# A change to a kernel

A Trainium2 kernel in raw Bass. Each change is traced through the code before it is run; then its result is given, and at the end why.

## The inputs

From the reference program:

~~~python
D_MODEL = 1024
BATCH = 1
SEQ = 512
DEPTH = 2
GRID_W = 64
CTX_LEN = 256
EPS = 1e-6
CONV_K = 3
DN_HEADS = 4
DN_DK = 128
DN_DV = 128
DN_DIRS = 2
DN_CHUNK = 64
ATT_HEADS = 8
ATT_KV_HEADS = 2
ATT_HD = 64
ATT_GROUPS = ATT_HEADS // ATT_KV_HEADS
Q_BLOCK = 128
ROPE_THETA = 10000.0
ROPE_AXIS_DIM = ATT_HD // 2
SC_DIM = D_MODEL
D_FF = 2816
N_EVEN = (DEPTH + 1) // 2
N_ODD = DEPTH // 2
DN_K_W = DN_HEADS * DN_DK
DN_V_W = DN_HEADS * DN_DV
DN_SCAL_W = DN_DIRS * DN_HEADS
ATT_Q_W = ATT_HEADS * ATT_HD
ATT_KV_W = ATT_KV_HEADS * ATT_HD
OFF_DN_K = 0
OFF_DN_V = OFF_DN_K + DN_K_W
OFF_DN_ALPHA = OFF_DN_V + DN_V_W
OFF_DN_BETA = OFF_DN_ALPHA + DN_SCAL_W
OFF_ATT_K = OFF_DN_BETA + DN_SCAL_W
OFF_ATT_V = OFF_ATT_K + ATT_KV_W
KV_COLS = OFF_ATT_V + ATT_KV_W
QO_DN_Q = 0
QO_DN_G = QO_DN_Q + DN_K_W
QO_ATT_Q = QO_DN_G + DN_V_W
Q_COLS = QO_ATT_Q + ATT_Q_W
PROJ_COLS = KV_COLS + Q_COLS
MIX_W = DN_V_W + ATT_Q_W
kernel_name = 'hybrid_deltanet_gqa_shortconv_dit_trunk'
~~~

The reference program's inputs, by name, type and shape:

~~~text
x: float32 [1, 512, 1024]
c: float32 [1, 1024]
ctx: float32 [1, 256, 1024]
c_ctx: float32 [1024]
mod_w: float32 [2, 1024, 6144]
mod_b: float32 [2, 6144]
norm_mix_pre: float32 [2, 1024]
norm_mix_post: float32 [2, 1024]
norm_ffn_pre: float32 [2, 1024]
norm_ffn_post: float32 [2, 1024]
hyb_w_in: float32 [1, 1024, 2832]
hyb_w_out: float32 [1, 1024, 1024]
dn_conv_w: float32 [1, 3, 1536]
dn_a_log: float32 [1, 2, 4]
dn_dt_bias: float32 [1, 2, 4]
dn_out_norm: float32 [1, 128]
att_q_norm: float32 [1, 64]
att_k_norm: float32 [1, 64]
sc_w_in: float32 [1, 1024, 3072]
sc_conv_w: float32 [1, 3, 1024]
sc_w_out: float32 [1, 1024, 1024]
ffn_w_up: float32 [2, 1024, 5632]
ffn_conv_w: float32 [2, 3, 2816]
ffn_w_down: float32 [2, 2816, 1024]
~~~

## The kernel

This version passes the check below. Parts that the changes do not touch are left out, as marked.

~~~python
import numpy as np
from contextlib import ExitStack
import concourse.bass as bass
from concourse import mybir
F32 = mybir.dt.float32
F32R = mybir.dt.float32r
ALU = mybir.AluOpType
ACT = mybir.ActivationFunctionType
AX = mybir.AxisListType
P = 128
D_MODEL, SEQ, CTX = 1024, 512, 256
ALL = CTX + SEQ
EPS = 1e-6
KC = D_MODEL // P
D_FF = 2816
FC = D_FF // P
HEADS, DK = 4, 128
DIRS = 2
A_HEADS, A_KV, HD = 8, 2, 64
GRID_W, ROPE_THETA = 64, 10000.0
NT = ALL // P
# ... lines 22 to 26 left out
MODS = 6 * KC
C_ID, C_ONE, C_TRI, C_NEG, C_B32, C_M64, C_BLK = 0, 1, 2, 4, 5, 6, 8
NCONST = C_BLK + 1
V_MIXPRE, V_MIXPOST, V_FFNPRE, V_FFNPOST = 0, 16, 32, 48
# ... lines 31 to 34 left out
UW = 256
U_HYB, U_WOUT, U_UP0, U_DOWN0 = 0, 12, 16, 38
U_SCIN, U_SCOUT, U_UP1, U_DOWN1 = 50, 62, 66, 88
# ... lines 38 to 41 left out
def hybrid_trunk(nc, A, out):
    ctx = ExitStack()
    with ctx:
# ... lines 45 to 53 left out
        def view(tile, pat, **k):
            return tile[:, :].rearrange(pat, **k)
# ... lines 56 to 58 left out
        modv = view(place("modv", 2 * MODS * 2), "p (l m w) -> p l m w", l=2, w=2)
# ... lines 60 to 73 left out
        def region(name, cols, at, dt=F32):
            return place(name, cols, dt, R + int(at * K))
# ... lines 76 to 91 left out
        mraw_a = [place(f"mod_raw_a{i}", 16 * P, F32, a0) for i, a0 in
                  enumerate([ring_at + KC * UW * 4 * j for j in range(2, 6)] + [R + j * K for j in (32, 40, 96, 104)])]
        mod_row = region("mod_row", 16 * P, 88)
        mraw_c = [view(place(f"mod_raw_c{i}", KC * UW, F32, ring_at + KC * UW * 4 * i), "p (k n) -> p k n", n=UW)
# ... lines 96 to 103 stand in the diff
        xc = view(region("xc", KC * CTX, 73), "p (c t) -> p c t", t=CTX)
        kT = view(region("kT", HEADS * ALL, 0), "p (h t) -> p h t", t=ALL)
# ... lines 106 to 116 left out
        slot_at = [ring_at + KC * UW * 4 * i for i in range(MSLOTS)]
        oT = view(place("oT", HEADS * SEQ, F32, slot_at[2]), "p (h t) -> p h t", t=SEQ)
        S = [view(region(f"S{d}", HEADS * P, 65 + 2 * d), "p (h t) -> p h t", t=P) for d in range(2)]
# ... lines 120 to 150 left out
        def sem(name):
            if name not in sems:
                sems[name] = ctx.enter_context(nc.semaphore(name))
            return sems[name]
        def rep(eng, n, body, peel=0):
            for i in range(peel):
                body(i)
            if n - peel > 1:
                with eng.Fori(peel, n) as i:
                    body(i)
            elif n > peel:
                body(peel)
        def cnt(value):
            return max(value, 0) if isinstance(value, int) else value
        PAIRS = MODS - 8
        EARLY, LEVEL_PAIRS = 12, 8
# ... lines 167 to 190 stand in the diff
            return [j for j in range(EARLY) if j // 2 + 1 == u]
        def e_count(k, again):
# ... lines 193 to 206 left out
        rv = [view(t, "p (k n) -> p k n", n=UW) for t in raw]
        wh = [view(t, "p (k n) -> p k n", n=UW) for t in whi]
        wl = [view(t, "p (k n) -> p k n", n=UW) for t in wlo]
# ... lines 210 to 265 left out
        def _(sp):
# ... lines 267 to 269 left out
            sc_out = A["sc_w_out"][0].rearrange("(k p) n -> p k n", p=P)
# ... lines 271 to 275 left out
            def mod_source(j):
                layer, part = divmod(8 + j, MODS // 2)
                return A["mod_w"][layer].rearrange("(k p) n -> p k n", p=P)[:, :, part * UW:(part + 1) * UW]
            def load_early(j):
                if j == 0:
                    sp.wait_ge(sem("h"), 2 * KC)
                elif j >= 2:
                    sp.wait_ge(sem("mod_acc"), acc_c(j - 2))
                sp.dma_start(mraw_e[j % 2][:, :, :], mod_source(j)).then_inc(sem(f"mod_e{j % 2}"), 16)
            def load_mod_pair(j):
                s, users = slot_of(j), slot_users(j)
                if users and users[-1] >= LATE:
# ... lines 288 to 300 stand in the diff
                sp.wait_ge(sem("w_lo"), cnt(u - 1))
            for k in range(KC):
# ... lines 303 to 306 left out
            for u in range(2):
                sp.dma_start(rv[u][:, :, :], w_in[:, :, u * UW:(u + 1) * UW]).then_inc(sem(f"w_raw{u}"), 16)
# ... lines 309 to 311 left out
            for u in range(2, 12):
# ... lines 313 to 315 left out
                raw_free(u)
                if u < 4:
                    sp.dma_start(rv[s][:, :, :], w_in[:, :, u * UW:(u + 1) * UW]).then_inc(sem(f"w_raw{s}"), 16)
                elif u == 4:
                    sp.dma_start(rv[s][:, :, :], w_in[:, :, O_AK:O_AK + UW]).then_inc(sem(f"w_raw{s}"), 16)
                elif u == 5:
                    sp.dma_start(rv[s][:, :, 0:P], w_in[:, :, O_ALPHA:O_ALPHA + P]).then_inc(sem(f"w_raw{s}"), 16)
                elif u < 8:
                    sp.dma_start(rv[s][:, :, :], w_in[:, :, O_Q + (u - 6) * UW:O_Q + (u - 5) * UW]).then_inc(sem(f"w_raw{s}"), 16)
                elif u < 10:
                    sp.dma_start(rv[s][:, :, :], w_in[:, :, O_G + (u - 8) * UW:O_G + (u - 7) * UW]).then_inc(sem(f"w_raw{s}"), 16)
                else:
                    for r in range(2):
                        for a in range(2):
                            o, to = O_AQ + a * 4 * HD + (2 * (u - 10) + r) * HD, r * P + a * HD
                            sp.dma_start(rv[s][:, :, to:to + HD], w_in[:, :, o:o + HD]).then_inc(sem(f"w_raw{s}"), 16)
                for j in early_at(u - 2):
                    load_early(j)
            def load_wout(u):
                s, q = u % 2, u - U_WOUT
                raw_free(u)
                cols = slice(q * UW, (q + 1) * UW)
                sp.dma_start(rv[s][:, 0:4, :], w_out[0:512, cols].rearrange("(k p) n -> p k n", p=P)).then_inc(sem(f"w_raw{s}"), 16)
                for a in range(2):
                    part = w_out[512 + 256 * a:768 + 256 * a, cols]
                    sp.dma_start(rv[s][HD * a:HD * (a + 1), 4:8, :], part.rearrange("(t p) n -> p t n", p=HD)).then_inc(sem(f"w_raw{s}"), 16)
            sp.wait_ge(sem("tile"), 2 * U_WOUT)
            sp.dma_start(cosT[:, :], A["cos"]).then_inc(sem("rope_in"), 16)
            sp.dma_start(sinT[:, :], A["sin"]).then_inc(sem("rope_in"), 16)
# ... lines 345 to 364 stand in the diff
                        u = 2 * i + (U_UP + part)
                        raw_free(u)
                        o = i * UW
                        sp.dma_start(rv[part][:, :, :], up[f][:, :, bass.ds(o + part * D_FF, UW)]).then_inc(sem(f"w_raw{part}"), 16)
                rep(sp, FC // 2, upb)
                def downb(i):
                    for q in range(6):
                        u = 6 * i + (U_DOWN + q)
                        k0, nk = DCH[q % 3]
                        raw_free(u)
                        o = i * (2 * UW) + (q // 3) * UW
                        sp.dma_start(rv[q % 2][:, 0:nk, :], down[f][:, k0:k0 + nk, bass.ds(o, UW)]).then_inc(sem(f"w_raw{q % 2}"), 16)
                rep(sp, 2, downb)
            ffn_loads(0, U_UP0, U_DOWN0)
            def cxb(i):
                for part in range(2):
                    raw_free(2 * i + (U_SCIN + part))
                    sp.dma_start(rv[part][:, :, :], sc_in[:, :, bass.ds(i * UW + (1 + part) * D_MODEL, UW)]).then_inc(sem(f"w_raw{part}"), 16)
            rep(sp, 4, cxb)
            def sqb(src, U0):
                def body(i):
                    for s in range(2):
# ... lines 387 to 397 stand in the diff
                sp.wait_ge(sem("out_ev"), n + 1)
                sp.dma_start(out[0, n * P:(n + 1) * P, :], xT[:, n, :]).then_inc(sem("stored"), 16)
            sp.wait_ge(sem("stored"), 16 * NL)
        @block.tensor
        def _(pe):
# ... lines 403 to 421 left out
            def mod_column(b, m, acc):
                mm(bank(b, 1, 16 + m), acc, ones[:, 0:1], start=True, stop=True).then_inc(sem("mod_done"), 1)
            def mod_columns(pairs):
                for j in pairs:
                    if j < LATE:
# ... lines 427 to 433 stand in the diff
                for j in range(n // P):
                    i = mm(bank(6, 1, NL * idx + j), sq[:, j * P:(j + 1) * P], ones[:, 0:1],
# ... lines 436 to 603 left out
                i.then_inc(sem("Z"), 1)
# ... lines 605 to 640 left out
                    pe.wait_ge(sem("S"), k - 1)
# ... lines 642 to 693 left out
                pe.wait_ge(sem("S"), k - 1)
# ... lines 695 to 758 left out
            NQ = SEQ // P
# ... lines 760 to 765 left out
            def values(hh, part):
                if part == 0:
                    pe.wait_ge(sem("PT"), NQ * (hh + 1))
# ... lines 769 to 775 left out
                if part == 2:
                    j.then_inc(sem("pv"), 1)
            pe.wait_ge(sem("Va"), 1)
            pe.wait_ge(sem("on"), 2 * HEADS)
            for i in range(A_HEADS * NQ + NQ + 1):
                if i < A_HEADS * NQ:
                    hh, qt = divmod(i, NQ)
                    t, half = hh % 4, hh // 4
                    r = slice(HD * half, HD * (half + 1))
# ... lines 785 to 787 left out
                    mm(bank(b + 1, CTX), aq[r, t, qt * P:(qt + 1) * P], ak[r, 512:768], start=True, stop=True).then_inc(sem("sc"), 1)
                if 2 <= i < A_HEADS * NQ + 2:
# ... lines 790 to 795 stand in the diff
                def k_tile(part, k):
                    for r in range(2):
# ... lines 798 to 804 left out
                for k in range(KC):
                    pe.wait_ge(sem("h"), h_count + k + 1)
                    k_tile(0, k)
                    if k < lag:
                        warm(b_warm, 1)
                    if k == lag:
                        pe.wait_ge(sem("w_lo"), U + 2)
                    if k >= lag:
                        k_tile(1, k - lag)
                for k in range(KC - lag, KC):
# ... lines 815 to 854 left out
            def out_units(u0, j, ready, count):
                b0 = out_base(j)
                for u in range(4):
# ... lines 858 to 860 left out
                    if u == 0:
                        if j:
                            pe.wait_ge(sem("scb"), KC - 2)
                        else:
                            pe.wait_ge(sem("expd"), A_HEADS * SEQ // P)
                        for k in range(KC):
                            pe.wait_ge(sem(ready), count(k))
                            for r in range(2):
                                hi, lo = tcol(r)(wh, k), tcol(r)(wl, k)
                                mm(bank(b0 + r), hi, mix_hi[:, k, :], start=k == 0, stop=False)
                                mm(bank(b0 + r), hi, mix_lo[:, k, :], start=False, stop=False)
                                i = mm(bank(b0 + r), lo, mix_hi[:, k, :], start=False, stop=k == KC - 1)
                                if k == KC - 1:
                                    i.then_inc(sem("tile"), 1)
# ... lines 875 to 881 stand in the diff
                        else:
                            i = last_tile(j, bank(b0 + t % 4), tcol(r), KC, mix_hi, mix_lo, s)
# ... lines 884 to 896 left out
            def ffn(f, U_UP, U_DOWN):
                j = 2 * f + 1
                def up_pair(i, par, j0, first=False):
# ... lines 900 to 903 left out
                    for part in range(2):
                        slot[0] = part
                        pe.wait_ge(sem("w_lo"), 2 * i + (U_UP + 2 * j0 + part + 1))
                        for r in range(2):
                            pe.wait_ge(sem(("g" if part else "c3") + "_free"), cnt(2 * i + (FC * f + 2 * j0 + r - 3)))
# ... lines 909 to 959 left out
            def cx(i, par, j0):
                b0 = up_base(1, par)
                if isinstance(i, int) and i == j0 == 0:
                    first_pair(b0, U_SCIN, KC * H_SC, spare(1) + 2)
                    return
                for part in range(2):
                    slot[0] = part
                    pe.wait_ge(sem("w_lo"), 2 * i + (U_SCIN + 2 * j0 + part + 1))
                    for r in range(2):
                        pe.wait_ge(sem("scu" if part else "scc"), cnt(2 * i + (2 * j0 + r - 3)))
# ... lines 970 to 973 left out
            rep(pe, 2, cx2, peel=1)
            pe.wait_ge(sem("scu"), KC - 2)
            def gate_b(i):
                for s in range(2):
# ... lines 978 to 986 stand in the diff
            boundary(3)
            turn_last(KC - 1)
        @block.scalar
        def _(act):
            def split_hi(u, s):
                act.wait_ge(sem(f"w_raw{s}"), rawcount(u, s))
                act.wait_ge(sem("tile"), cnt(2 * u - 2))
                nc.scalar.activation(whi[s][:, :], raw[s][:, :], ACT.Copy).then_inc(sem("w_hi"), 1)
# ... lines 995 to 1022 left out
            for half in range(2):
                act.dma_start(vrow[V_QN:V_QN + 1, 0, half * HD:(half + 1) * HD], A["att_q_norm"]).then_inc(sem("vec_in"), 16)
                act.dma_start(vrow[V_KN:V_KN + 1, 0, half * HD:(half + 1) * HD], A["att_k_norm"]).then_inc(sem("vec_in"), 16)
# ... lines 1026 to 1036 left out
            def products(slot):
                for k in range(KC):
                    i = nc.scalar.activation(slot[:, k, :], slot[:, k, :], ACT.Copy, scale=cvec[:, k, 0:1])
                i.then_inc(sem("mod_prod"), 1)
# ... lines 1041 to 1131 left out
            for s in range(NT):
# ... lines 1133 to 1137 left out
                for j in DN_MODS[s]:
                    act.wait_ge(sem(f"mod_in{slot_of(j)}"), landed(j))
# ... lines 1140 to 1156 left out
            for h in range(HEADS):
                act.wait_ge(sem("on"), 2 * h + 2)
                nc.scalar.activation(mix_hi[:, h, :], oT[:, h, :], ACT.Copy).then_inc(sem("on_hi"), 1)
            NQ = SEQ // P
            def turn_hi(i):
                hh, qt = divmod(i, NQ)
                act.wait_ge(sem("Ptr"), i + 1)
                if hh >= 2:
                    act.wait_ge(sem("pv"), cnt(hh - 1))
                nc.scalar.activation(PTh[hh % 2][:, :, qt * P:(qt + 1) * P], bank(4, ALL).rearrange("p (n t) -> p n t", t=P), ACT.Copy).then_inc(sem("PTh"), 1)
            def head_hi(hh):
                half, t = hh // 4, hh % 4
                r = slice(HD * half, HD * (half + 1))
                act.wait_ge(sem("pv"), hh + 1)
                nc.scalar.activation(mix_hi[r, 4 + t, :], bank(6)[r], ACT.Copy).then_inc(sem("ahh"), 1)
            for i in range(A_HEADS * NQ + NQ + 2):
                if 2 <= i < A_HEADS * NQ + 2:
                    turn_hi(i - 2)
                if i < A_HEADS * NQ:
                    act.wait_ge(sem("mx"), 2 * i + 2)
                    act.wait_ge(sem("Ptr"), cnt(i - 2))
                    nc.scalar.activation(prob[i % 3][:, :], bank(2 * (i % 2), ALL), ACT.Exp, scale=HD ** -0.5,
# ... lines 1179 to 1186 stand in the diff
                if j == 3:
                    if t >= 3:
# ... lines 1189 to 1191 left out
                if t >= 3:
                    act.wait_ge(sem("ya"), yz_adds(j, t - 2))
# ... lines 1194 to 1199 stand in the diff
                        act.wait_ge(sem("tile"), 2 * (u0 + u) + r + 1)
# ... lines 1201 to 1210 stand in the diff
                if j < 3:
                    split_hi(u, 1)
# ... lines 1213 to 1215 left out
            def ffn(f, U_UP, U_DOWN):
                cw = lambda k, j: vec[:, 3 + f, bass.ds(j + 22 * k, 1)]
                def up_pair(i, par, j0):
                    tl = lambda r: 2 * i + (FC * f + 2 * j0 + r)
                    u = 2 * i + (U_UP + 2 * j0)
                    act.wait_ge(sem("tile"), 4 * i + (2 * (U_UP + 2 * j0) + 2))
                    split_hi(u + 2, 0)
                    for r in range(2):
                        act.wait_ge(sem("mid"), cnt(tl(r) - 3))
                        nc.scalar.activation(tmp[2 * par + r][:, :], bank(up_base(f, par) + r), ACT.Copy, scale=cw(1, 2 * i + (2 * j0 + r))).then_inc(sem("c1"), 1)
# ... lines 1226 to 1228 left out
                    act.wait_ge(sem("tile"), 4 * i + (2 * (U_UP + 2 * j0) + 4))
                    split_hi(u + 3, 1)
                    for r in range(2):
                        act.wait_ge(sem("g_free"), tl(r) + 1)
                        nc.scalar.activation(mid_hi[:, bass.ds(2 * i + (2 * j0 + r), 1), :].rearrange("p c t -> p (c t)"), tmp[2 * par + r][:, :], ACT.Copy).then_inc(sem("ghi"), 1)
# ... lines 1234 to 1263 left out
            def cx(i, par, j0):
                tl = lambda r: 2 * i + (2 * j0 + r)
                for part in range(2):
                    act.wait_ge(sem("tile"), 4 * i + (2 * (U_SCIN + 2 * j0 + part) + 2))
                    split_hi(2 * i + (U_SCIN + 2 * j0 + part + 2), part)
                    for r in range(2):
                        if part == 0:
                            act.wait_ge(sem("scv"), cnt(tl(r) - 3))
                            nc.scalar.activation(tmp[2 * par + r][:, :], bank(up_base(1, par) + r), ACT.Copy).then_inc(sem("scc"), 1)
                        else:
                            act.wait_ge(sem("scu"), tl(r) + 1)
# ... lines 1275 to 1278 left out
            rep(act, 2, cx2, peel=1)
            def gate_b(i):
                for s in range(2):
                    act.wait_ge(sem("tile"), 4 * i + (2 * (U_SCIN + 8 + s) + 2))
                    split_hi(2 * i + (U_SCIN + 8 + s + 2), s)
                    for r in range(2):
# ... lines 1285 to 1291 stand in the diff
            boundary(3, None, 0, None)
        @block.vector
        def _(dve):
            V = nc.vector
            def split_lo(u, s):
                dve.wait_ge(sem("w_hi"), u + 1)
                V.tensor_tensor(wlo[s][:, :], raw[s][:, :], f32(whi[s][:, :]), ALU.subtract).then_inc(sem("w_lo"), 1)
# ... lines 1299 to 1302 left out
            def apply_pre(hb, X, t4, row, n, pre, shift, hi, lo):
                def low(c):
                    dve.wait_ge(sem("h_hi"), KC * hb + c + 1)
                    V.scalar_tensor_tensor(out=lo[:, c, :], in0=t4[c % 2][:, 0:n], scalar=shift(c),
                                               in1=f32(hi[:, c, :]), op0=ALU.add, op1=ALU.subtract).then_inc(sem("h"), 1)
# ... lines 1308 to 1336 left out
            V.tensor_tensor(modv[:, 0, 0:16, :], bank(0, 32).rearrange("p (m w) -> p m w", w=2),
                            bc(vec[:, 1, 0:16], 2), ALU.add).then_inc(sem("modv"), 1)
            dve.wait_ge(sem("modv"), 1)
            def pre_weights(k, l, m, w, row):
                return V.scalar_tensor_tensor(out=pre_w[:, k, :], in0=modv[:, l, m:m + KC, w], scalar=1.0,
                                              in1=vec[:, 0, row:row + KC], op0=ALU.add, op1=ALU.mult)
            pre_weights(0, 0, KC, 0, V_MIXPRE)
            pre_weights(4, 0, KC, 1, V_MIXPRE).then_inc(sem("norm_w"), 1)
            dve.wait_ge(sem("norm_w"), 1)
# ... lines 1346 to 1352 left out
            def early_products(u):
                for j in early_at(u):
                    if j % 2:
                        dve.wait_ge(sem("mod_e1"), 16 * (j // 2 + 1))
                        V.tensor_tensor(mraw_e[1][:, :, :], mraw_e[1][:, :, :], bc(cvec[:, :, 0], UW), ALU.mult).then_inc(sem("mod_prod1"), 1)
            dnw = lambda k, j: vec[:, 2, 12 * k + j:12 * k + j + 1]
            n1 = n2 = 0
            for u in range(U_WOUT):
# ... lines 1361 to 1363 left out
                for stream in ("ctx", "lat"):
                    mine = [j for j in jobs if j[0] == stream]
                    for _, r, dst, ps, j in mine:
                        dve.wait_ge(sem("cv1"), cnt(n1 + 2 - r if stream == "ctx" else n1 + 1))
                        n = dst.shape[1]
                        V.scalar_tensor_tensor(out=dst[:, 1:n], in0=ps[:, 0:n - 1], scalar=dnw(0, j), in1=dst[:, 1:n],
                                                   op0=ALU.mult, op1=ALU.add).then_inc(sem("cv2"), 1)
                        n1 += 1
                    for _, r, dst, ps, j in mine:
                        dve.wait_ge(sem("cv2"), n2 + 1)
                        n = dst.shape[1]
                        V.scalar_tensor_tensor(out=dst[:, 0:n - 1], in0=ps[:, 1:n], scalar=dnw(2, j),
                                                   in1=dst[:, 0:n - 1], op0=ALU.mult, op1=ALU.add).then_inc(sem("ev"), 1)
# ... lines 1377 to 1441 left out
            dve.wait_ge(sem("mod_done"), 2 * EARLY)
# ... lines 1443 to 1488 left out
                dve.wait_ge(sem("Z"), z_count(k // 2, level, d))
# ... lines 1490 to 1522 left out
            def new_state(k):
# ... lines 1524 to 1529 left out
                else:
                    dve.wait_ge(sem("S"), k - 1)
# ... lines 1532 to 1535 left out
                i.then_inc(sem("S"), 1)
# ... lines 1537 to 1599 left out
            def vec_part(l, m, n, b):
                V.tensor_tensor(modv[:, l, m:m + n, 0], bank(b, n, 16 + MODS * l + m), vec[:, 1, MODS * l + m:MODS * l + m + n],
# ... lines 1602 to 1626 stand in the diff
                V.tensor_tensor(t[:, 0:4, :], t[:, 0:4, :], t[:, 4:8, :], ALU.add).then_inc(sem("late"), 1)
# ... lines 1628 to 1636 stand in the diff
            dve.wait_ge(sem("osd"), 2)
            V.tensor_tensor(Vl[:, :, :].rearrange("p n t -> p (n t)"), bank(4, ALL),
                                f32(Vh[:, :, :]).rearrange("p n t -> p (n t)"), ALU.subtract).then_inc(sem("Va"), 1)
            for h in range(HEADS):
                dve.wait_ge(sem("orow"), h + 1)
                V.scalar_tensor_tensor(out=oT[:, h, :], in0=oT[:, h, :], scalar=vec[:, 0, V_DNOUT:V_DNOUT + 1],
                                           in1=bank(h), op0=ALU.mult, op1=ALU.mult).then_inc(sem("on"), 1)
                dve.wait_ge(sem("on"), 2 * h + 1)
                V.tensor_tensor(oT[:, h, :], oT[:, h, :], gT[:, h, :], ALU.mult).then_inc(sem("on"), 1)
# ... lines 1646 to 1648 left out
            NQ = SEQ // P
# ... lines 1650 to 1654 left out
            def turn_lo(i):
                hh, qt = divmod(i, NQ)
# ... lines 1657 to 1660 left out
            def head_lo(hh):
                half, t = hh // 4, hh % 4
                r = slice(HD * half, HD * (half + 1))
                dve.wait_ge(sem("ahh"), hh + 1)
                V.tensor_tensor(mix_lo[r, 4 + t, :], bank(6)[r], f32(mix_hi[r, 4 + t, :]), ALU.subtract).then_inc(sem("mix0"), 1)
            for i in range(A_HEADS * NQ + NQ + 2):
                if i < A_HEADS * NQ:
                    dve.wait_ge(sem("sc"), i + 1)
# ... lines 1669 to 1671 left out
                if 1 <= i <= A_HEADS * NQ:
                    normalize(i - 1)
                if 2 <= i < A_HEADS * NQ + 2:
# ... lines 1675 to 1682 stand in the diff
                dve.wait_ge(sem("ysq"), KC * j + t + 1)
                V.tensor_scalar(y[:, t, :], b, pw, None, ALU.mult).then_inc(sem("yev"), 1)
# ... lines 1685 to 1687 left out
                if j < 3 and 1 <= t < ACC:
                    dve.wait_ge(sem("xz"), xz_count(j, t))
                    V.tensor_tensor(tmp[3][:, :], tmp[3][:, :], qx[t % 2][:, :], ALU.add).then_inc(sem("xz"), 1)
            def y_units(u0, j):
                for u in range(4):
                    for r in range(2):
# ... lines 1694 to 1705 stand in the diff
                dve.wait_ge(sem("rstd"), 2 * j + 3)
                dve.wait_ge(sem("stat"), 2 * j + 4)
                V.tensor_tensor(SU, norm_sums(j, 1), R1C, ALU.mult).then_inc(sem("bs"), 1)
                dve.wait_ge(sem("bs"), 5 * j + 1)
                V.scalar_tensor_tensor(out=SV, in0=norm_sums(j, 2), scalar=2.0, in1=SU, op0=ALU.mult, op1=ALU.add).then_inc(sem("bs"), 1)
# ... lines 1711 to 1715 left out
                V.tensor_tensor(SXX, SXX, SU, ALU.add).then_inc(sem("bs"), 1)
# ... lines 1717 to 1725 left out
                def low(c):
                    dve.wait_ge(sem("h_hi"), KC * hb + c + 1)
                    V.scalar_tensor_tensor(out=h_lo[:, c, :], in0=tmp[c % 2][:, :], scalar=shift(c),
                                           in1=f32(h_hi[:, c, :]), op0=ALU.add, op1=ALU.subtract).then_inc(sem("h"), 1)
                scaled(0)
                for c in range(KC):
# ... lines 1732 to 1734 left out
                    V.tensor_tensor(x[:, c, :], x[:, c, :], y[:, c, :], ALU.add).then_inc(sem("x_new"), 1)
# ... lines 1736 to 1744 left out
            def last_boundary():
# ... lines 1746 to 1751 left out
                for n in range(NL):
                    V.scalar_tensor_tensor(out=xT[:, n, w:], in0=bank(spare(3) + 1 + n // 2, 2 * P, 2 * P * (n % 2)),
                                           scalar=R1C[:, n:n + 1], in1=xT[:, n, w:], op0=ALU.mult, op1=ALU.add)
                    V.scalar_tensor_tensor(out=xT[:, n, 0:w], in0=zT[:, n, 0:w], scalar=R1C[:, n:n + 1],
                                           in1=xT[:, n, 0:w], op0=ALU.mult, op1=ALU.add).then_inc(sem("out_ev"), 1)
            def conv(src, acc, w, name, count, last):
                for r in range(2):
                    V.scalar_tensor_tensor(out=acc(r)[:, 1:SEQ], in0=src(r)[:, 0:SEQ - 1], scalar=w(0, r),
                                               in1=acc(r)[:, 1:SEQ], op0=ALU.mult, op1=ALU.add).then_inc(sem(name), 1)
                for r in range(2):
                    dve.wait_ge(sem(name), count(r))
                    V.scalar_tensor_tensor(out=acc(r)[:, 0:SEQ - 1], in0=src(r)[:, 1:SEQ], scalar=w(2, r),
                                               in1=acc(r)[:, 0:SEQ - 1], op0=ALU.mult, op1=ALU.add).then_inc(sem(last), 1)
# ... lines 1765 to 1798 left out
            dve.wait_ge(sem("norm_w"), 2)
# ... lines 1800 to 1803 left out
            def cx(i, par, j0):
# ... lines 1805 to 1808 left out
                for r in range(2):
                    dve.wait_ge(sem("scc"), tl(r) + 1)
                    V.tensor_tensor(tmp[2 * par + r][:, :], tmp[2 * par + r][:, :], bank(up_base(1, par) + 2 + r), ALU.mult).then_inc(sem("scu"), 1)
                dve.wait_ge(sem("scu"), tl(1) + 1)
                dve.wait_ge(sem("scv1"), tl(1) + 1)
                conv(lambda r: tmp[2 * par + r], flat,
                     lambda k, r: vec[:, 0, bass.ds(2 * i + (2 * j0 + r + V_SCCONV + 8 * k), 1)],
# ... lines 1816 to 1819 left out
            rep(dve, 2, cx2)
            def gate_b(i):
                for s in range(2):
                    split_lo(2 * i + (U_SCIN + 8 + s + 2), s)
# ... lines 1824 to 1829 left out
                    for r in range(2):
                        t = 4 * i + (2 * s + r)
# ... lines 1832 to 1838 stand in the diff
            last_boundary()
        @block.gpsimd
        def _(pool):
            G = nc.gpsimd
            def post_squares(idx):
                t4, n = (tmp, SEQ) if idx else (ctmp, CTX)
                for c in range(KC):
# ... lines 1846 to 1848 left out
                    else:
                        pool.wait_ge(sem("sqadd"), sq_adds(idx) + c)
                        i = G.tensor_tensor(t4[2][:, 0:n], t4[2][:, 0:n], t4[c % 2][:, 0:n], ALU.add)
                    i.then_inc(sem("sqadd"), 1)
            def mod_add(n, dst, a, b):
                if n % 3:
                    pool.wait_ge(sem("mod_acc"), n)
                G.tensor_tensor(dst, a, b, ALU.add).then_inc(sem("mod_acc"), 1)
            def mod_parts(j):
                early = j < EARLY
                slot = mraw_e[j % 2] if early else mraw_c[slot_of(j)]
                pool.wait_ge(sem("mod_prod1" if early and j % 2 else "mod_prod"), j // 2 + 1 if early else j - EARLY // 2 + 1)
                mod_add(3 * j, slot[:, 0:4, :], slot[:, 0:4, :], slot[:, 4:8, :])
                mod_add(3 * j + 1, slot[:, 0:2, :], slot[:, 0:2, :], slot[:, 2:4, :])
                if early and j >= 6:
                    pool.wait_ge(sem("mod_done"), 2 * (j - 5))
                mod_add(3 * j + 2, macc[:, j % 6, :] if early else slot[:, 0, :], slot[:, 0, :], slot[:, 1, :])
# ... lines 1866 to 1886 left out
            def expand_turned(k):
# ... lines 1888 to 1891 left out
                if k >= 3 and k % 2:
                    pool.wait_ge(sem("Xa"), 2 * k - 3)
                    pool.wait_ge(sem("Z"), z_count(k // 2 - 1, 1, 1))
# ... lines 1895 to 1916 left out
            for s in range(-1, NT):
# ... lines 1918 to 1927 left out
                if s >= 0:
                    for j in DN_MODS[s]:
                        mod_parts(j)
# ... lines 1931 to 1939 left out
                        expand_plain(e)
                if 1 <= s < NT - 1:
# ... lines 1942 to 1947 stand in the diff
                    if t > 1:
                        pool.wait_ge(sem("ya"), yz_adds(j, t - 1))
                    a, q = (acc_y, qy) if j < 3 else (tmp[2], tmp)
                    G.tensor_tensor(a[:, :], a[:, :], q[t % 2][:, :], ALU.add).then_inc(sem("ya"), 1)
                    if j < 3:
                        pool.wait_ge(sem("zsq"), KC * j + t + 1)
                        G.tensor_tensor(acc_z[:, :], acc_z[:, :], qz[t % 2][:, :], ALU.add).then_inc(sem("ya"), 1)
# ... lines 1955 to 1988 left out
~~~

## The check

Each version is built for the chip and then run in the instruction-level simulator with its race detector on. The run must end, and the outputs must be finite and agree with the reference within bounds. A version can fail by a data race, a semaphore race, a deadlock, NaN or inf, wrong values, a read of memory that it has not written, or a refusal by the build. The simulator fills memory that was never written with NaN and refuses most reads of bytes that still belong to an earlier tile. The race detector takes semaphore waits and drains, with what follows from them, as order. Queue order serves between TensorE's matmuls and transposes, except in the row-tile case below; on another engine it does not order a compute instruction's write after an earlier compute instruction's read, whatever the distance. It also counts as data races, when nothing orders them, two engines on one PSUM bank and 32-partition quadrant, reads included; two matmuls from different row tiles of one tiling mode into one bank and quadrant; and two Pool instructions in which different Q7 cores both read or both write the same 16 partitions, the cores being counted from each operand's start partition. A wait on an engine's compute instruction covers its earlier compute instructions. Most reads of SBUF or PSUM bytes last written under another tensor's name are refused, padding included.

## Change 1, to the kernel above

~~~diff
--- before.py
+++ after.py
@@ -96,8 +96,8 @@
                   for i in range(MSLOTS)]
         mraw_e = [view(place(f"mod_raw_e{i}", KC * UW, F32, a0), "p (k n) -> p k n", n=UW)
                   for i, a0 in enumerate((tmp_at, R + 73 * K))]
-        mraw_l = [view(region(f"mod_raw_l{i}", KC * UW, 32 + 8 * i), "p (k n) -> p k n", n=UW) for i in range(6)]
-        lsum = view(region("late_sums", 8 * UW, 80), "p (j n) -> p j n", n=UW)
+        mraw_l = [view(region(f"mod_raw_l{i}", KC * UW, 40 + 8 * i), "p (k n) -> p k n", n=UW) for i in range(1, 6)]
+        lsum = view(region("late_sums", 6 * UW, 120), "p (j n) -> p j n", n=UW)
         macc = view(region("mod_sums", 6 * UW, 81), "p (j n) -> p j n", n=UW)
         hc_hi = view(region("hc_hi", KC * CTX, 57, F32R), "p (c t) -> p c t", t=CTX)
         hc_lo = view(region("hc_lo", KC * CTX, 65, F32R), "p (c t) -> p c t", t=CTX)
@@ -167,24 +167,21 @@
         DN_MODS = [[12], [13], [14], [15], [16, 17], [18, 19]]
         def acc_c(j):
             return 3 * (j + 1)
-        LATE = EARLY + LEVEL_PAIRS
-        LATE_HALF = (PAIRS - LATE) // 2
+        ATT0, LATE = EARLY + LEVEL_PAIRS, EARLY + LEVEL_PAIRS + 8
+        def mod_block(i, lag):
+            return [j for j in range(ATT0, LATE) if 4 * (j - ATT0) + lag == i]
         def slot_of(j):
-            if j < LATE:
-                return (j - EARLY) % 2
-            i = j - LATE
-            return i % 6 if i < LATE_HALF else 2 + (i - LATE_HALF) % 4
+            return (j - EARLY) % 2 if j < ATT0 else (3, 5, 1)[(j - ATT0) % 3] if j < LATE else 1 + (j - LATE) % 5
         def slot_users(j):
             return [i for i in range(EARLY, j) if slot_of(i) == slot_of(j)]
-        def late_at(half, t):
-            j0 = LATE + LATE_HALF * half
-            return [j for j in range(j0, j0 + LATE_HALF) if (j - j0) // 2 == t]
+        def late_at(t):
+            return [j for j in range(LATE, PAIRS) if j - LATE == t]
         def late_sums(j):
             return 3 * (j - LATE + 1)
         def column_bank(j):
-            return 7 if j < LATE else 5 if j < LATE + LATE_HALF else 1
+            return 7 if j < LATE else 1
         def slot_tile(j):
-            return mraw_c[slot_of(j)] if j < LATE else mraw_l[slot_of(j)]
+            return mraw_c[slot_of(j)] if j < LATE else mraw_l[slot_of(j) - 1]
         def landed(j):
             return 16 * (len(slot_users(j)) + 1)
         def early_at(u):
@@ -288,13 +285,12 @@
                     sp.wait_ge(sem("late"), late_sums(users[-1]))
                 elif users:
                     sp.wait_ge(sem("mod_done"), 2 * (users[-1] + 1))
+                elif s == 3:
+                    sp.wait_ge(sem("Z"), 4 * NT)
+                elif s == 5:
+                    sp.wait_ge(sem("o"), 8)
+                    sp.wait_ge(sem("S"), 2 * NT - 2)
                 if j == LATE:
-                    sp.wait_ge(sem("on"), 2 * HEADS)
-                if j == LATE + 1:
-                    sp.wait_ge(sem("sc"), A_HEADS * SEQ // P)
-                if j == LATE + 2:
-                    sp.wait_ge(sem("pv"), A_HEADS)
-                if j == LATE + LATE_HALF:
                     sp.wait_ge(sem("tile"), 2 * U_SCIN)
                 sp.dma_start(slot_tile(j)[:, :, :], mod_source(j)).then_inc(sem(f"mod_in{s}"), 16)
             def raw_free(u):
@@ -345,20 +341,16 @@
             for u in range(U_WOUT - 2, U_WOUT + 2):
                 for j in early_at(u):
                     load_early(j)
-            for j in range(EARLY, LATE):
+            for j in range(EARLY, ATT0 + 2):
                 load_mod_pair(j)
-            sp.wait_ge(sem("mod_done"), 2 * LATE)
-            sp.wait_ge(sem("o"), 8)
+            sp.wait_ge(sem("mod_done"), 2 * ATT0 - 2)
             load_wout(12)
+            for j in range(ATT0 + 2, LATE):
+                load_mod_pair(j)
+            sp.wait_ge(sem("mod_done"), 2 * LATE - 4)
             load_wout(13)
-            for j in range(LATE, LATE + 4):
-                load_mod_pair(j)
             load_wout(14)
-            for j in range(LATE + 4, LATE + 6):
-                load_mod_pair(j)
             load_wout(15)
-            for j in range(LATE + 6, LATE + LATE_HALF):
-                load_mod_pair(j)
             def ffn_loads(f, U_UP, U_DOWN):
                 def upb(i):
                     for part in range(2):
@@ -387,11 +379,11 @@
                         raw_free(2 * i + (U0 + s))
                         sp.dma_start(rv[s][:, :, :], src[:, :, bass.ds(i * (2 * UW) + s * UW, UW)]).then_inc(sem(f"w_raw{s}"), 16)
                 rep(sp, 2, body)
-            for j in range(LATE + LATE_HALF, LATE + LATE_HALF + 4):
+            for j in range(LATE, LATE + 5):
                 load_mod_pair(j)
             sqb(sc_in, U_SCIN + 8)
             sqb(sc_out, U_SCOUT)
-            for j in range(LATE + LATE_HALF + 4, PAIRS):
+            for j in range(LATE + 5, PAIRS):
                 load_mod_pair(j)
             ffn_loads(1, U_UP1, U_DOWN1)
             for n in range(NL):
@@ -427,7 +419,7 @@
                         pe.wait_ge(sem("mod_acc"), acc_c(j))
                     else:
                         pe.wait_ge(sem("late"), late_sums(j))
-                    acc = macc[:, j % 6, :] if j < EARLY else slot_tile(j)[:, 0, :] if j < LATE else lsum[:, (j - LATE) % 8, :]
+                    acc = macc[:, j % 6, :] if j < EARLY else slot_tile(j)[:, 0, :] if j < LATE else lsum[:, (j - LATE) % 6, :]
                     for part in range(2):
                         mod_column(column_bank(j), 16 + 2 * j + part, acc[:, part * P:(part + 1) * P])
             def sum_columns(sq, idx, n, first, last):
@@ -790,6 +782,7 @@
                     turn(i - 2)
                 if i >= 6 and (i - 6) % NQ < 3:
                     values((i - 6) // NQ, (i - 6) % NQ)
+                mod_columns(mod_block(i, 3))
             tcol = lambda r: (lambda w, k: w[slot[0]][:, k, r * P:(r + 1) * P])
             slot = [0]
             def first_pair(b0, U, h_count, b_warm, lag=3):
@@ -875,7 +868,8 @@
                         continue
                     for r in range(2):
                         t = 2 * u + r
-                        mod_columns(late_at(j // 2, t - 3))
+                        if j:
+                            mod_columns(late_at(KC + t - 4))
                         bank_free(j, t)
                         if t < KC - 1:
                             i = mm3(bank(b0 + t % 4), tcol(r), KC, mix_hi, mix_lo, s)
@@ -978,9 +972,14 @@
                     slot[0] = s
                     pe.wait_ge(sem("w_lo"), 2 * i + (U_SCIN + 8 + s + 1))
                     for r in range(2):
+                        t = 4 * i + 2 * s + r
+                        if t == 4:
+                            pe.wait_ge(sem("scc"), KC)
+                            pe.wait_ge(sem("scu"), KC)
+                        mod_columns(late_at(t - 4))
                         pe.wait_ge(sem("scb"), cnt(4 * i + (2 * s + r - 3)))
                         mm3(bank(4 + 2 * s + r), tcol(r), KC, h_hi, h_lo, s).then_inc(sem("tile"), 1)
-            rep(pe, 2, gate_b, peel=1)
+            rep(pe, 2, gate_b, peel=2)
             out_units(U_SCOUT, 2, "mix1", lambda k: k + 1)
             boundary(2)
             ffn(1, U_UP1, U_DOWN1)
@@ -1179,8 +1178,14 @@
                                          bias=stat[:, 32 + i:33 + i], accum_out=stat[:, 64 + i:65 + i]).then_inc(sem("expd"), 1)
                 if i >= 9 and (i - 9) % NQ == 0:
                     head_hi((i - 9) // NQ)
-                if i in (10, 20):
-                    split_hi(U_WOUT + i // 20, i // 20)
+                for j in mod_block(i, 0):
+                    act.wait_ge(sem(f"mod_in{slot_of(j)}"), landed(j))
+                    products(mraw_c[slot_of(j)])
+                if i == 16:
+                    split_hi(U_WOUT, 0)
+                if i == A_HEADS * NQ + 1:
+                    act.wait_ge(sem("mod_done"), 2 * LATE)
+                    split_hi(U_WOUT + 1, 1)
             act.wait_ge(sem("norm_w"), 2)
             def y_squares(j, t):
                 b = bank(out_base(j) + t % 4)
@@ -1194,6 +1199,10 @@
                 nc.scalar.activation((qy[t % 2] if t else acc_y)[:, :], b, ACT.Square).then_inc(sem("ysq"), 1)
                 act.wait_ge(sem("yev"), KC * j + t + 1)
                 nc.scalar.activation((qz[t % 2] if t else acc_z)[:, :], y[:, t, :], ACT.Square).then_inc(sem("zsq"), 1)
+            def late_products(t):
+                for jj in late_at(t):
+                    act.wait_ge(sem(f"mod_in{slot_of(jj)}"), landed(jj))
+                    products(slot_tile(jj))
             def y_units(u0, j):
                 for u in range(4):
                     for r in range(2):
@@ -1201,10 +1210,9 @@
                         y_squares(j, 2 * u + r)
                     if u < 3:
                         split_hi(u0 + u + 2, u % 2)
-                    for t in (2 * u, 2 * u + 1):
-                        for jj in late_at(j // 2, t):
-                            act.wait_ge(sem(f"mod_in{slot_of(jj)}"), landed(jj))
-                            products(slot_tile(jj))
+                    if j:
+                        for t in (2 * u, 2 * u + 1):
+                            late_products(KC + t)
             def boundary(j, u, hb, shift):
                 act.wait_ge(sem("stat"), 2 * j + 3)
                 nc.scalar.activation(R1C, norm_sums(j, 0), ACT.Sqrt, scale=1.0 / D_MODEL, bias=eps[:, :]).then_inc(sem("sd"), 1)
@@ -1285,7 +1293,9 @@
                         t = 4 * i + (2 * s + r)
                         act.wait_ge(sem("scb"), t + 1)
                         nc.scalar.activation(mix_hi[:, bass.ds(t, 1), :].rearrange("p c t -> p (c t)"), tmp[2 * s + r][:, :], ACT.Copy).then_inc(sem("mhi"), 1)
-            rep(act, 2, gate_b)
+                    for r in range(2):
+                        late_products(4 * i + 2 * s + r)
+            rep(act, 2, gate_b, peel=2)
             y_units(U_SCOUT, 2)
             boundary(2, U_UP1 + 1, 4, lambda c: modv[:, 1, 3 * KC + c, 0:1])
             ffn(1, U_UP1, U_DOWN1)
@@ -1602,25 +1612,26 @@
                                 ALU.add).then_inc(sem("modv"), 1)
             def post_weights(k, l, m, row):
                 return V.tensor_tensor(post_w[:, k, :], modv[:, l, m * KC:(m + 1) * KC, 0], vec[:, 0, row:row + KC], ALU.mult)
-            m1, m2 = 2 * (LATE - MODS // 2 + 8), 2 * (LATE + LATE_HALF - MODS // 2 + 8)
+            late_m = 2 * (LATE - MODS // 2 + 8)
             def norm_weights():
                 dve.wait_ge(sem("mod_done"), 2 * LATE)
                 vec_part(0, 16, MODS - 16, 7)
-                vec_part(1, 0, m1, 7)
+                vec_part(1, 0, late_m, 7)
                 dve.wait_ge(sem("modv"), 3)
                 pre_weights(1, 0, 4 * KC, 0, V_FFNPRE)
+                pre_weights(2, 1, KC, 0, V_MIXPRE + KC)
                 post_weights(0, 0, 2, V_MIXPOST)
-                post_weights(1, 0, 5, V_FFNPOST).then_inc(sem("norm_w"), 1)
-            def later_weights(half):
-                dve.wait_ge(sem("mod_done"), 2 * (LATE + LATE_HALF * (half + 1)))
-                vec_part(1, m2 if half else m1, MODS - m2 if half else m2 - m1, 1 if half else 5)
-                dve.wait_ge(sem("modv"), 4 + half)
-                if half:
-                    pre_weights(3, 1, 4 * KC, 0, V_FFNPRE + KC)
-                    post_weights(3, 1, 5, V_FFNPOST + KC).then_inc(sem("norm_w"), 1)
-                else:
-                    pre_weights(2, 1, KC, 0, V_MIXPRE + KC)
-                    post_weights(2, 1, 2, V_MIXPOST + KC).then_inc(sem("norm_w"), 1)
+                post_weights(1, 0, 5, V_FFNPOST)
+                post_weights(2, 1, 2, V_MIXPOST + KC).then_inc(sem("norm_w"), 1)
+            def later_weights():
+                dve.wait_ge(sem("mod_done"), 2 * PAIRS)
+                vec_part(1, late_m, MODS - late_m, 1)
+                dve.wait_ge(sem("modv"), 4)
+                pre_weights(3, 1, 4 * KC, 0, V_FFNPRE + KC)
+                post_weights(3, 1, 5, V_FFNPOST + KC).then_inc(sem("norm_w"), 1)
+            def late_sums_at(t):
+                for jj in late_at(t):
+                    late_adds(jj)
             def late_adds(j):
                 t, n = slot_tile(j), late_sums(j) - 3
                 dve.wait_ge(sem("mod_prod"), j - EARLY // 2 + 1)
@@ -1628,9 +1639,9 @@
                 dve.wait_ge(sem("late"), n + 1)
                 V.tensor_tensor(t[:, 0:2, :], t[:, 0:2, :], t[:, 2:4, :], ALU.add).then_inc(sem("late"), 1)
                 dve.wait_ge(sem("late"), n + 2)
-                if j >= LATE + 8:
-                    dve.wait_ge(sem("mod_done"), 2 * (j - 7))
-                V.tensor_tensor(lsum[:, (j - LATE) % 8, :], t[:, 0, :], t[:, 1, :], ALU.add).then_inc(sem("late"), 1)
+                if j >= LATE + 6:
+                    dve.wait_ge(sem("mod_done"), 2 * (j - 5))
+                V.tensor_tensor(lsum[:, (j - LATE) % 6, :], t[:, 0, :], t[:, 1, :], ALU.add).then_inc(sem("late"), 1)
             dve.wait_ge(sem("gate"), HEADS)
             dve.wait_ge(sem("osd"), 1)
             V.reciprocal(odev[:, :], odev[:, :]).then_inc(sem("orc"), 1)
@@ -1675,8 +1686,10 @@
                     turn_lo(i - 2)
                 if i >= 9 and (i - 9) % NQ == 0:
                     head_lo((i - 9) // NQ)
-                if i in (10, 20):
-                    split_lo(U_WOUT + i // 20, i // 20)
+                if i == 16:
+                    split_lo(U_WOUT, 0)
+                if i == A_HEADS * NQ + 1:
+                    split_lo(U_WOUT + 1, 1)
             norm_weights()
             def y_tile(j, t):
                 b, pw = bank(out_base(j) + t % 4), post_w[:, j, t:t + 1]
@@ -1694,12 +1707,12 @@
                         dve.wait_ge(sem("tile"), 2 * (u0 + u) + r + 1)
                         t = 2 * u + r
                         y_tile(j, t)
-                        if t == KC - 2:
-                            later_weights(j // 2)
+                        if j == 2 and t == KC - 2:
+                            later_weights()
                         if r and u < 3:
                             split_lo(u0 + u + 2, u % 2)
-                        for jj in late_at(j // 2, t - 1):
-                            late_adds(jj)
+                        if j:
+                            late_sums_at(KC + t - 2)
             def boundary(j, u, pre, hb, shift):
                 dve.wait_ge(sem("sd"), 2 * j + 3)
                 V.reciprocal(R1C, R1C).then_inc(sem("rstd"), 1)
@@ -1832,7 +1845,9 @@
                         flat = lambda m: m[:, bass.ds(t, 1), :].rearrange("p c t -> p (c t)")
                         dve.wait_ge(sem("mhi"), t + 1)
                         V.tensor_tensor(flat(mix_lo), tmp[2 * s + r][:, :], f32(flat(mix_hi)), ALU.subtract).then_inc(sem("mix1"), 1)
-            rep(dve, 2, gate_b)
+                    for r in range(2):
+                        late_sums_at(4 * i + 2 * s + r - 2)
+            rep(dve, 2, gate_b, peel=2)
             y_units(U_SCOUT, 2)
             boundary(2, U_UP1 + 1, 3, 4, lambda c: modv[:, 1, 3 * KC + c, 0:1])
             ffn(1, U_UP1, U_DOWN1)
@@ -1942,6 +1957,8 @@
                     for e in (k + 2, k + 3):
                         n = CHUNK_ORDER[e % 2][s + 1] - NTC
                         G.tensor_tensor(qg[e % 2][:, :, :], qg[e % 2][:, :, :], qT[:, :, n * P:(n + 1) * P], ALU.mult).then_inc(sem("qg"), 1)
+            for j in range(EARLY + LEVEL_PAIRS, LATE):
+                mod_parts(j)
             for j in range(4):
                 for t in range(1, ACC):
                     pool.wait_ge(sem("ysq"), KC * j + t + 1)
~~~

### Trace

1. Hunks in order.
- Allocation: `mraw_l` becomes five tiles at region 48, 56, 64, 72, 80; `lsum` has 6 rows at region 120.
- Helpers: `ATT0`=20, `LATE`=28, `PAIRS`=40; `mod_block`, `slot_of`, one-argument `late_at`, `column_bank` 7 or 1.
- SP: waits for slots 3 and 5; pairs 20-27 around `load_wout`; pairs 28-32 before `sqb(sc_in)`, pairs 33-39 after `sqb(sc_out)`.
- PE: `mod_columns` in attention, in `out_units` when j is nonzero, in `gate_b`; row index `% 6`.
- ACT: products in attention, splits moved to i=16 and i=33, `late_products` in `gate_b` and `y_units`.
- DVE: `norm_weights` and `later_weights` regrouped, `late_adds` modulo 6, `late_sums_at` in `gate_b` and `y_units`.
- Pool: `mod_parts` for pairs 20-27 before the post-norm sums.

2. Slots. Pairs 12-19 alternate 0,1. Pairs 20-27 take 3,5,1,3,5,1,3,5. Pairs 28-39 take 1,2,3,4,5,1,2,3,4,5,1,2. `mraw_c[5]` needs MSLOTS of at least 6; its value is left out. `mraw_a` does use ring positions 2 to 5. This stays open, without a finding.

3. Attention loads. Could `load_wout(12)` overwrite a live slot 0? Its last pair is 18, and `mod_done` ≥ 2*20-2 = 38 covers pairs 0-18. The removed `o` ≥ 8 is still taken by SP when it loads pair 21 in slot 5. For slot 1 the last pair is 25; the wait 2*28-4 = 52 covers it. Both hold.

4. Attention progress. ACT products for pair 20+n come at i=4n, PE columns at i=4n+3. Pair 23 reuses slot 3 after `mod_done` 42, which PE reaches at i=3, while ACT needs it at i=12. Pair 27 needs `mod_done` 50 (pair 24, PE i=19), and ACT wants it at i=28. `split_hi(U_WOUT + 1, 1)` at i=33 waits `mod_done` 56, given at PE i=31. Pool runs 20-27 in order on `mod_prod`. No cycle appears here.

5. Column arithmetic. `late_m` = 2*(28-24+8) = 24. Pair 27 part 1 has m = 16+55 = 71 = 48+23, the last that `vec_part(1, 0, 24, 7)` reads. Pairs 28-39 give m 72-95, which `vec_part(1, 24, 24, 1)` reads. `pre_weights(2, 1, KC, ...)` reads 8-15 and `post_weights(2, 1, 2, ...)` reads 16-23, both below 24. The `modv` count is 1, then 3, then 4, which matches the waits. `norm_w` now ends at 3; the printed waits ask for 1 and 2 only.

6. Late schedule on ACT. `late_at(t)` gives pair 28+t. In `gate_b`, inside the `s` loop, the order is `split_hi(2 * i + (U_SCIN + 8 + s + 2), s)`, then the `mix_hi` copies, then `late_products(4 * i + 2 * s + r)`. With U_SCIN=50:
- i=0,s=0: split 60, products 28, 29.
- i=0,s=1: split 61, products 30, 31.
- i=1,s=0: split 62, products 32, 33.
- i=1,s=1: split 63, products 34, 35.

7. Has SP issued pair 33 by then? SP issues 28-32, then `sqb(sc_in, 58)` for units 58-61, then `sqb(sc_out, 62)` for units 62-65, and only then pairs 33 onwards. Before unit 65, `raw_free(65)` waits `w_lo` ≥ 64. `split_lo(u)` waits `w_hi` ≥ u+1 and raises `w_lo` to u+1, so 64 means `split_lo(63)` has run, and that needs `split_hi(63)`.

8. `split_hi(63)` is ACT's work at i=1,s=1. ACT is at i=1,s=0, in `late_products(5)`, on `act.wait_ge(sem(f"mod_in{slot_of(jj)}"), landed(jj))` for pair 33. Slot 1 users before it are 13, 15, 17, 19, 22, 25, 28, so `landed` is 16*8 = 128. Only seven loads (112) have been issued. Could another load raise `mod_in1`? Pair 33 itself is the eighth. The cycle is ACT on `mod_in1`, SP on `w_lo` 64, DVE on `w_hi` 64, back to ACT. No printed line breaks it, and it holds for any timing.

9. Is unit 63 perhaps split earlier? `cx` splits `U_SCIN + 2*j0 + part + 2 + 2i`, that is units up to 59; `y_units(62)` starts at unit 64. Only `gate_b` splits 60-63. The cycle stands.

10. Late schedule on PE. `gate_b` calls `late_at(t - 4)` for t=0..7, giving pairs 28-31. In `out_units` the `u == 0` branch ends in `continue`, so the call `late_at(KC + t - 4)` runs for t=2..7 only, giving offsets 6-11, pairs 34-39. Offsets 4 and 5, pairs 32 and 33, are never turned into columns. Do hidden lines supply them? The earlier schedule's printed calls covered all pairs (t-3 = 0..4, two each), and the unchanged hidden lines gain no call.

11. Consequence: `mod_done` stops at 2*38 = 76, while DVE's `later_weights` waits for 2*PAIRS = 80 at j=2, t=6. That is a second permanent wait, later than the first.

12. DVE late sums: offsets 0-5 in `gate_b`, then KC+t-2 = 6..11 at t=0..5 of `y_units`, complete before t=6. Row reuse: pair 34 waits `mod_done` 58, covering pair 28. This part is sound.

13. Bank 1 in `gate_b`: the t=4 waits on `scc` and `scu` ≥ 8 precede the first late column, and the matmuls there use banks 4-7. Who else holds region 80-88 and 120-126 during `cx` and `gate_b` lies in lines left out, so no race is claimed.

14. Weighing. The ACT, SP, DVE cycle at the second trip of `gate_b` is certain on every schedule and met first; the missing columns for pairs 32 and 33 would hang DVE afterwards. The unseen memory map could hold a race, but nothing printed shows one. The forecast is that the run stops in deadlock.

Verdict before the run: it deadlocks (chance of passing: 2 in 100).

### Result

The version deadlocked.

~~~text
DeadlockException: Deadlock detected!
simulate(): machine quiescent with 40 timeline(s) still parked — deadlock:
  core 0 I-10805: parked on SemWait { wait: SyncWait { sync_type: semaphore, id: 212, ant_name: Some("w_hi"), wait_mode: sem_ge_imm, wait_value: Some(64), wait_reg: None }, receive_overhead_ns: 7 }
  core 0 I-11701: parked on SemWait { wait: SyncWait { sync_type: semaphore, id: 200, ant_name: Some("ysq"), wait_mode: sem_ge_imm, wait_value: Some(18), wait_reg: None }, receive_overhead_ns: 35 }
  core 0 I-11780: parked on SemWait { wait: SyncWait { sync_type: semaphore, id: 113, ant_name: Some("w_lo"), wait_mode: sem_ge_reg, wait_value: None, wait_reg: Some("SP_tmp_468") }, receive_overhead_ns: 0 }
  core 0 I-5475: parked on SemWait { wait: SyncWait { sync_type: semaphore, id: 208, ant_name: Some("mix1"), wait_mode: sem_ge_imm, wait_value: Some(7), wait_reg: None }, receive_overhead_ns: 29 }
[cut]
~~~

## Trying a fix

Steps 7 to 9 found this fault: the cut message parks DVE on `w_hi` 64, SP on `w_lo` from a register and PE on `mix1` 7. The patch delays ACT's product for pair 33 until after `split_hi` of unit 63, and also supplies the columns that step 10 misses.

~~~diff
--- before.py
+++ after.py
@@ -870,4 +870,6 @@
                         t = 2 * u + r
                         if j:
+                            if t == 2:
+                                mod_columns(late_at(4) + late_at(5))
                             mod_columns(late_at(KC + t - 4))
                         bank_free(j, t)
@@ -1213,5 +1215,5 @@
                     if j:
                         for t in (2 * u, 2 * u + 1):
-                            late_products(KC + t)
+                            late_products(KC + t - 1)
             def boundary(j, u, hb, shift):
                 act.wait_ge(sem("stat"), 2 * j + 3)
@@ -1295,5 +1297,5 @@
                         nc.scalar.activation(mix_hi[:, bass.ds(t, 1), :].rearrange("p c t -> p (c t)"), tmp[2 * s + r][:, :], ACT.Copy).then_inc(sem("mhi"), 1)
                     for r in range(2):
-                        late_products(4 * i + 2 * s + r)
+                        late_products(4 * i + 2 * s + r - 1)
             rep(act, 2, gate_b, peel=2)
             y_units(U_SCOUT, 2)
~~~

ACT now stops at pair 32 before it splits unit 63, so SP can load unit 65 and then pair 33. Pairs 35 to 39 follow in `y_units`, in time for DVE. PE turns pairs 32 and 33 before tile 2, so `mod_done` reaches 80 before tile 7. The remaining risk is the memory map at regions 80 and 120 and the hidden users of bank 1 and ring slots 3 and 5, where the deadlock may have hidden a race. Chance of passing: 72 in 100.

The patched version passed the check.

The run confirms that the two edits together end in a pass; neither edit was run alone, and the patched version was not run on a chip. The patch cures the cycle by moving each late product on ACT, from pair 28 on, one call later: pair 33 now falls in the trip that has already split unit 63, and pair 39 comes at u=2 instead of u=1. SP's order is kept; issuing pair 33 before unit 65 is another place to mend.

## Why change 1 failed

The deciding rule comes from the code: a wait whose increment sits behind it in the cycle never passes, whatever the timing. Before the change `gate_b` on ACT held no products. The pairs that SP issued after `sqb(sc_out, U_SCOUT)` were taken up in `y_units`, after unit 63 was split.

For the columns the rule is a count: `mod_done` rises by two per pair, so without pairs 32 and 33 it ends at 76 against the wait for 80. The Trainium skill's page on debugging hangs names unsatisfiable semaphore waits as a cause, so a chip would hang too.

The trace in hindsight. The forecast before the run was right, and by the real cause. Steps 6 to 8 decided it, and the message matches their cycle.

Steps 10 and 11 named a second fault, columns missing for pairs 32 and 33. The patched version does not have it: the first hunk of the patch adds them at t=2. That second hang was never run, as the first came before it. Step 2's doubt about MSLOTS and step 13's about the region map rested on left-out lines. Since the patch leaves both untouched, its pass settles them as far as the check goes.

To carry over. When loads and their consumers are moved to a new place in several engines' loops, write each engine's issue order beside the others and check that no load stands behind a buffer wait whose release comes after that load's own consumer. Also count that every scheduled index is called, including in branches that end in `continue`.
